# A change to a kernel

A Trainium2 kernel in Tile. Each change is traced through the code before it is run; then its result is given, and at the end why.

## The inputs

From the reference program:

~~~python
D_MODEL = 1024
BATCH = 1
SEQ = 512
DEPTH = 1
MIX_WIDTH = D_MODEL
MLSTM_WIDTH = D_MODEL // 2
MLSTM_HEADS = 4
MLSTM_HEAD_DIM = MLSTM_WIDTH // MLSTM_HEADS
CHUNK = 64
CONV_WIDTH = 4
POOL_WIDTH = MIX_WIDTH - MLSTM_WIDTH
POOL_WINDOWS = (2, 4, 8, 16)
POOL_GROUP = POOL_WIDTH // len(POOL_WINDOWS)
N_IN = 4 * MLSTM_WIDTH + 2 * MLSTM_HEADS + POOL_WIDTH
MEM_LEN = 256
XATTN_HEADS = 4
XATTN_HEAD_DIM = D_MODEL // XATTN_HEADS
N_EXPERTS = 16
N_GROUPS = 4
EXPERTS_PER_GROUP = N_EXPERTS // N_GROUPS
TOP_K = 2
D_EXPERT = D_MODEL // 4
MOE_BLOCK = 128
DEEPNORM_ALPHA = (2 * DEPTH) ** 0.25
DEEPNORM_BETA = (8 * DEPTH) ** -0.25
LN_EPS = 1e-5
GRID_W = 64
CTX_LEN = 256
N_MIXERS = 3
HY_ORDER = 2
HY_FILTER_WIDTH = 64
HY_EMB_DIM = 33
HY_INNER_MLPS = 2
HY_DECAY_TARGET = 1e-2
HY_SHORT_DECAY_PCT = 0.3
HY_LONG_DECAY_PCT = 1.5
RW_HEAD_DIM = 64
RW_HEADS = D_MODEL // RW_HEAD_DIM
RW_DECAY_LORA = max(32, int(round(1.8 * D_MODEL ** 0.5 / 32)) * 32)
RW_GN_EPS = 64e-5
def setup_inputs(seed=0):
    out = dict(first_inputs(seed))
    for name, value in second_inputs(seed + 1).items():
        if name != "x":
            out[name + "_2"] = value
    return out
def setup_inputs(seed=0):
    import zlib
    import numpy as np
    out = dict(_drawn_inputs(seed))
    spreads = {}
    factors = {'b_i': 64.0,
     'head_norm_g': 4.231,
     'router_bias': 2.877,
     'ln_moe_b': 2.857,
     'hy_b_in_2': 3.639,
     'hy_conv_b_2': 3.456,
     'hy_f_b1_2': 2.795,
     'hy_f_freq_2': 8.0,
     'hy_b_out_2': 3.732,
     'pool_scale': 3.311}
    for name, (base, spread) in spreads.items():
        noise = np.random.default_rng([zlib.crc32(name.encode()), seed]).standard_normal(out[name].shape)
        drawn = base * np.exp(spread * noise) if base else spread * noise
        out[name] = __import__('jax').numpy.asarray(drawn.astype(out[name].dtype))
    for name, factor in factors.items():
        out[name] = (out[name] * factor).astype(out[name].dtype)
    return out
~~~

## The kernel

This version passes the check below. Parts that the changes do not touch are left out, as marked.

~~~python
import math
from contextlib import contextmanager, nullcontext
import numpy as np
import concourse.bass as bass
import concourse.tile as tile
from concourse import mybir
F32 = mybir.dt.float32
F32R = mybir.dt.float32r
BF16 = mybir.dt.bfloat16
I32 = mybir.dt.int32
AF = mybir.ActivationFunctionType
ALU = mybir.AluOpType
AX = mybir.AxisListType
PSUM = bass.MemoryType.PSUM
DRAM = bass.MemoryType.DRAM
P = 128
S = 512
D = 1024
E = 16
NS = 64
CAP = 128
ALPHA = 2.0 ** 0.25
A1 = ()
DN = 4
TE = 13
A2 = (0,)
PERM = np.concatenate([np.arange(256), np.arange(511, 255, -1)])
def _cols(w, n=P):
    k, m = w.shape
    return w.reshape(k // P, P, m // n, n).transpose(2, 1, 0, 3)
def _rows(w, kk=2, n=512):
    k, m = w.shape
    return w.reshape(k // P // kk, kk, P, m // n, n).transpose(3, 0, 2, 1, 4).reshape(-1, P, kk, n)
def _pc(v):
    return v.reshape(-1, P).T
def _pad_cols(w, n):
    k, m = w.shape
    z = np.zeros((P, k // P, n), np.float32)
    z[:, :, :m] = w.reshape(k // P, P, m).transpose(1, 0, 2)
    return z
def _constants():
    c = {}
    c["ident"] = np.eye(P)
    c["tri"] = np.triu(np.ones((P, P)), 1)
    sg = np.zeros((P, 2, 4))
    sr = np.zeros((P, 16))
    for g in range(4):
        for h in range(4):
            sg[32 * g + h, 0, h] = 1
            sg[32 * g + 4 + h, 1, h] = 1
        for e in range(E):
            sr[32 * g + e, e] = 1
    c["sg"], c["sr"] = sg, sr
    sh = np.zeros((4, 4, P))
    for h in range(4):
        sh[h, h] = 1
    c["sh"] = sh
    pinv = np.zeros((P, 4, 16))
    for g, w in enumerate((2, 4, 8, 16)):
        pinv[:, g] = 1.0 / np.minimum(np.arange(1, 17), w)
    c["pinv"] = pinv
    rows, gw = S // 64, 64
    r = np.repeat(np.arange(rows), gw).astype(np.float64)
    q = np.tile(np.arange(gw), rows).astype(np.float64)
    om = 1.0 / (10000.0 ** (np.arange(256) / 256.0))
    place = np.concatenate([r == i for i in range(rows)] + [q == i for i in range(gw)] + [r >= 0]).reshape(-1, S)
    c["place"] = place[:, PERM].reshape(-1, 4, P)
    table = np.zeros((rows + gw, D))
    for n, m, o in ((rows, 0, 0), (gw, rows, 512)):
        a = np.arange(n)[:, None] * om
        table[m:m + n, o:o + 512] = np.concatenate([np.sin(a), np.cos(a)], 1)
    c["table"] = table
    j = np.arange(1, 257)
    tt = np.concatenate([j, 512 - j])
    tt[511] = 0
    f = np.linspace(1e-4, 15, 16).astype(np.float32).astype(np.float64)
    ang = f[None] * (2.0 * math.pi * tt / S)[:, None]
    c["feat"] = np.concatenate([(tt / (S - 1.0))[:, None], np.cos(ang), -np.sin(ang)], 1).T
    dl = np.abs(np.linspace(math.log(1e-2) / 1.5, math.log(1e-2) / 0.3, D))
    win = np.exp(-(tt / (S - 1.0))[:, None] * dl[None])
    win[511] = 0.0
    c["win"] = win.reshape(4, P, 2, 512).transpose(2, 1, 0, 3)
    fc = np.concatenate([np.arange(0, 512, 2), np.arange(1, 512, 2)]).astype(np.float64)
    fs = fc.copy()
# ... lines 85 to 108 left out
    eb[:, 2] = np.tile([4.0, 3.0, 2.0, 1.0], 4)
# ... lines 110 to 112 left out
def layout(i):
# ... lines 114 to 143 left out
    o["modb"] = g["mod_b_2"]
    o["wh"] = _cols(g["hy_w_in_2"][0])
    o["hbc"] = np.stack([_pc(g["hy_b_in_2"][0]), _pc(g["hy_conv_b_2"][0])]
                        + [_pc(g["hy_conv_w_2"][0, t]) for t in range(3)], 2)
    o["fw1"] = g["hy_f_w1_2"][0]
    o["fbq"] = np.stack([g["hy_f_b1_2"][0], g["hy_f_b2_2"][0, 0], g["hy_f_b2_2"][0, 1],
                         g["hy_f_freq_2"][0]], 1)
    o["fw2"] = g["hy_f_w2_2"][0].transpose(1, 0, 2)
    f3 = g["hy_f_w3_2"][0].reshape(64, 2, 2048)
    o["fw3"] = np.concatenate([f3, f3], 0)
    o["fbias"] = g["hy_f_bias_2"][0].reshape(1, 2048)
    o["who"] = _rows(g["hy_w_out_2"][0])
    o["rw2"] = _pad_cols(g["moe_router_2"][0], 32)
    w1 = g["moe_w1_2"][0].reshape(E, 8, P, 4, 512).transpose(0, 3, 2, 1, 4)
    w3 = g["moe_w3_2"][0].reshape(E, 8, P, 4, 512).transpose(0, 3, 2, 1, 4)
    o["w13"] = np.stack([w1[:, 0], w1[:, 1], w3[:, 0], w3[:, 1], w1[:, 2], w1[:, 3], w3[:, 2], w3[:, 3]], 1)
    o["w2"] = g["moe_w2_2"][0].reshape(E, 4, 4, P, D).transpose(0, 1, 3, 2, 4)
    return {k: np.ascontiguousarray(v, dtype=np.float32) for k, v in o.items()}
class Sp:
    def __init__(self, h, l):
        self.h, self.l = h, l
    def __getitem__(self, i):
        return Sp(self.h[i], self.l[i])
class Halves:
    def __init__(self, parts):
        self.parts = parts
    def __getitem__(self, i):
        return self.parts[i[1] // 4][(i[0], i[1] % 4) + tuple(i[2:])]
class Builder:
    def __init__(self, tc, T, out, dbg=None, upto=99):
        self.tc, self.nc, self.T, self.out = tc, tc.nc, T, out
        self.dbg, self.upto = dbg or {}, upto
        self.nev = 0
    def dump(self, name, ap):
        if name in self.dbg:
            self.nc.gpsimd.dma_start(self.dbg[name], ap)
    def cst(self, name, shape=None, src=None, eng=None):
        src = self.T[name] if src is None else src
        t = self.C.tile(list(src.shape) if shape is None else shape, F32, name="c_" + name, tag="c_" + name)
        (eng or self.nc.sync).dma_start(t, src)
        return t
    def mm(self, ps, a, b, first=True, last=True, skip=False):
        te = self.nc.tensor
        if isinstance(a, Sp):
            te.matmul(ps, a.h, b.h, start=first, stop=False, skip_group_check=skip)
            te.matmul(ps, a.h, b.l, start=False, stop=False, skip_group_check=skip)
            self.lastmm = te.matmul(ps, a.l, b.h, start=False, stop=last, skip_group_check=skip)
        else:
            te.matmul(ps, a, b, start=first, stop=last, skip_group_check=skip)
    def split(self, f, d, lo_eng=None, hi_eng=None):
        nc = self.nc
        if hi_eng is None:
            nc.scalar.activation(d.h, f, AF.Copy)
        else:
            hi_eng.tensor_copy(d.h, f)
        (lo_eng or nc.gpsimd).tensor_tensor(d.l, f, d.h.bitcast(F32), op=ALU.subtract)
        return d
    def evac_split(self, ps, d):
        self.evac = self.nc.scalar.activation(d.h, ps, AF.Copy)
        self.nc.vector.tensor_tensor(d.l, ps, d.h.bitcast(F32), op=ALU.subtract)
    def stage(self, src, eng=None):
        n = int(np.prod(src.shape[1:]))
        f = self.W.tile([P, 1024], F32, name="w", tag="w", bufs=self.nw)[:, :n]
        (eng or self.nc.sync).dma_start(f.rearrange("p (a b) -> p a b", b=src.shape[2]), src)
        return f
    def load_w(self, src, lo_eng=None, hi_eng=None, extra=None, eng=None, staged=None):
        f = self.stage(src, eng) if staged is None else staged
        n = f.shape[1]
        if extra is not None:
            t = extra
        else:
            self.nld += 1
            p = self.V if self.V and self.nld % 2 else self.W
            t = p.tile([P, 2, 1024], F32R, name="wh", tag="wh", bufs=3)
        r = lambda q: q[:, :n].rearrange("p (a b) -> p a b", b=src.shape[2])
        self.split(f, Sp(t[:, 0, :n], t[:, 1, :n]), lo_eng, hi_eng)
        return Sp(r(t[:, 0]), r(t[:, 1]))
    def load_f(self, src):
        return self.stage(src).rearrange("p (a b) -> p a b", b=src.shape[2])
    def psum(self, shape=None, name="ps"):
        return self.PS.tile(shape or [P, 512], F32, name=name, tag="ps", bufs=2)
    def psumt(self, name="pt"):
        return self.PS.tile([P, 512], F32, name=name, tag="pt", bufs=2)
    def psum2(self, name="pb"):
        return self.PS.tile([P, 2, 512], F32, name=name, tag="pb", bufs=2)
    def big(self, shape, dt=F32, name="A"):
        t = self.A.tile([P, 4128], dt, name=name, tag="A", bufs=self.na)
        n = int(np.prod(shape[1:]))
        v = t[:, :n]
        if len(shape) == 3:
            v = v.rearrange("p (a b) -> p a b", b=shape[2])
        elif len(shape) == 4:
            v = v.rearrange("p (a b c) -> p a b c", b=shape[2], c=shape[3])
        return v
    def bigsp(self, shape, name):
        return Sp(self.big(shape, F32R, name + "h"), self.big(shape, F32R, name + "l"))
    def wide(self, n=1024, name="wide"):
        return self.K.tile([P, 1024], F32, name=name, tag="row", bufs=self.nrow)[:, :n]
    def small(self, shape, name, dt=F32, bufs=4):
        return self.K.tile(shape, dt, name=name, tag=name, bufs=bufs)
    def work(self, n=512, dt=F32, name="wk"):
        t = self.K.tile([P, 520], dt, name=name, tag="wk", bufs=self.nwk)
        return t[:, :n]
    def rowbc(self, src_row, n=1024, eng=None):
        t = self.wide(n, "row")
        (eng or self.nc.sync).dma_start(t, src_row.to_broadcast([P, n]))
        return t
    def rsqrt(self, v, n, tag):
        y = self.small([P, n], tag + "y")
        self.lastpow = self.nc.gpsimd.tensor_tensor(y, v, self.mhalf[:, :n], op=ALU.pow)
        return y
    def ln_stats(self, r, eps):
        vec = self.nc.vector
        st = self.small([P, 2, 6], "lst")
        for h in range(2):
            vec.bn_stats(st[:, h], r[h] if isinstance(r, list) else r[:, h * 512:(h + 1) * 512])
        mv = self.small([P, 2], "lmv")
        vec.bn_aggr(mv, st.rearrange("p a b -> p (a b)"))
        ve = self.small([P, 1], "lve")
        vec.tensor_scalar(ve, mv[:, 1:2], eps, None, op0=ALU.add)
        return mv[:, 0:1], self.rsqrt(ve, 1, "l")
    def ln_stats_act(self, r, eps, junk):
        act, vec = self.nc.scalar, self.nc.vector
        s = self.small([P, 4], "lsa", bufs=2)
        act.activation(junk, r, AF.Copy, accum_out=s[:, 0:1])
        vec.tensor_scalar(s[:, 1:2], s[:, 0:1], 1.0 / D, None, op0=ALU.mult)
        vec.tensor_scalar(s[:, 2:3], s[:, 0:1], -1.0 / D, None, op0=ALU.mult)
        act.activation(junk, r, AF.Square, bias=s[:, 2:3], accum_out=s[:, 3:4])
        ve = self.small([P, 1], "lve")
        vec.tensor_scalar(ve, s[:, 3:4], 1.0 / D, eps, op0=ALU.mult, op1=ALU.add)
        return s[:, 1:2], self.rsqrt(ve, 1, "l")
    def ln_affine(self, r, eps, g, b, out=None, junk=None):
        vec = self.nc.vector
        mu, rs = self.ln_stats(r, eps) if junk is None else self.ln_stats_act(r, eps, junk)
        out = r if out is None else out
        vec.scalar_tensor_tensor(out, r, mu, g, op0=ALU.subtract, op1=ALU.mult)
        return vec.scalar_tensor_tensor(out, out, rs, b, op0=ALU.mult, op1=ALU.add)
    def ln_modulate(self, r, sc, sh, out, spread, sums=False):
        if not spread:
            return self.ln_affine(r, 1e-6, sc, sh, out=out, junk=out if sums else None)
        nc = self.nc
        mu, rs = self.ln_stats_act(r, 1e-6, out) if sums else self.ln_stats(r, 1e-6)
        nm = self.small([P, 1], "nmr")
        nc.vector.scalar_tensor_tensor(nm, mu, -1.0, rs, op0=ALU.mult, op1=ALU.mult)
        nc.scalar.activation(out, r, AF.Identity, bias=nm, scale=rs)
        nc.gpsimd.tensor_tensor(out, out, sc, op=ALU.mult)
        return nc.gpsimd.tensor_tensor(out, out, sh, op=ALU.add)
    def transpose_rows(self, src, j, d, scale=1.0):
        for h in range(2):
            ps = self.psumt()
            for k in range(4):
                c = (4 * h + k) * P
                self.turned = self.nc.tensor.transpose(ps[:, k * P:(k + 1) * P], src[:, c:c + P], self.ident)
            v = ps.rearrange("p (k t) -> p k t", t=P)
            t = slice(j * P, (j + 1) * P)
# ... lines 299 to 304 left out
    def phase(self, name):
        old = self.C
        with self.tc.tile_pool(name="ph" + name, bufs=1, side="right") as self.C:
            yield
        self.C = old
    def run(self):
        from contextlib import ExitStack
        tc, T = self.tc, self.T
        self.nw, self.nwh, self.na, self.nwk, self.nrow = 3, 6, 7, 5, 2
        with ExitStack() as st:
            self.C = st.enter_context(tc.tile_pool(name="C", bufs=1))
            self.K = st.enter_context(tc.tile_pool(name="K", bufs=2))
            self.A = st.enter_context(tc.tile_pool(name="A", bufs=1))
            self.PS = st.enter_context(tc.tile_pool(name="PS", bufs=2, space=PSUM))
            self.Z = st.enter_context(tc.tile_pool(name="Z", bufs=1))
            self.DR = st.enter_context(tc.tile_pool(name="DR", bufs=1, space=DRAM))
            self.setup()
            self.nw, self.nwf, self.V, self.nld = 3, 2, None, 0
            with ExitStack() as st:
                self.W = st.enter_context(tc.tile_pool(name="W", bufs=1))
                with self.phase("F"), tc.tile_pool(name="F", bufs=1) as self.F:
                    self.interleave((self.mixer(), 26), (self.filters(), 150))
                self.V = st.enter_context(tc.tile_pool(name="V", bufs=1))
# ... lines 328 to 355 left out
            if self.upto >= 6:
                with tc.tile_pool(name="W2", bufs=1, reuse_waits="tile") as self.W:
                    self.moe2(xr, hl, sv, af)
    def setup(self):
        nc = self.nc
        self.ident = self.cst("ident")
        self.ones = self.C.tile([P, P], F32, name="ones")
        nc.vector.memset(self.ones, 1.0)
        self.mhalf = self.C.tile([P, 4], F32, name="mhalf")
        nc.vector.memset(self.mhalf, -0.5)
        self.l1c = self.C.tile([P, 16], F32, name="l1c")
        self.hbc = self.cst("hbc")
        self.hw = self.C.tile([P, 24, 4], F32, name="hw")
    def interleave(self, *gens):
        live = [[g, 0.0, float(t)] for g, t in gens]
        while live:
            m = min(live, key=lambda q: q[1] / q[2])
            try:
                m[1] += next(m[0])
            except StopIteration:
                live.remove(m)
    def filters(self):
        nc, T = self.nc, self.T
        vec, act, pool, te = nc.vector, nc.scalar, nc.gpsimd, nc.tensor
        self.kd = self.DR.tile([2, 2, 4, P, 2, 512], F32, name="kd")
        self.kdb = self.DR.tile([2, 2, P, 512], F32, name="kdb")
# ... lines 382 to 409 left out
        ah = self.C.tile([P, 512], F32R, name="ah")
        act.activation(ah[:64], a, AF.Copy)
        vec.tensor_tensor(ah[64:], a, ah[:64].bitcast(F32), op=ALU.subtract)
        a0 = self.C.tile([64, 1], F32, name="a0")
        vec.tensor_copy(a0, a[:, 511:512])
        fkt = self.big([P, 2, 2, 1024], F32R, name="fk")
        for i in range(2):
            f = self.stage(T["fk"][:, 2 * i:2 * i + 2].rearrange("p f c k n -> p (f c) (k n)"))
            self.split(f, Sp(fkt[:, 0, i], fkt[:, 1, i]))
        v5 = lambda t: t.rearrange("p i (f c k n) -> p (i f) c k n", f=2, c=2, k=2)
        fk = Sp(v5(fkt[:, 0]), v5(fkt[:, 1]))
        kbt = self.C.tile([P, 2, 2, P], F32R, name="kb")
        kb = self.split(self.load_f(T["fkb"]), Sp(kbt[:, 0], kbt[:, 1]))
        yield 3
        fl = lambda t: t.rearrange("p a b -> p (a b)")
        for q in range(4):
            o, hf = q // 2, q % 2
            cols = slice(q * 512, (q + 1) * 512)
            bc = self.C.tile([P, 512], F32, name="bc")
            nc.sync.dma_start(bc, T["fbias"][:, cols].to_broadcast([P, 512]))
            h0 = self.C.tile([P, 512], F32, name="h0")
            for u in (1, 0):
# ... lines 432 to 440 left out
                wu = self.C.tile([P, 512], F32, name="wu", tag="fw", bufs=1)
                vec.tensor_tensor(wu, f3[:, 1], f3[:, 0], op=ALU.subtract if u else ALU.add)
                w3 = self.F.tile([P, 2, 512], F32R, name="w3", tag="w3", bufs=1)
# ... lines 444 to 460 left out
                yield 3
                if not u:
                    vec.tensor_tensor(sd[:, 0], sd[:, 0], sd[:, 1], op=ALU.max)
                    vec.tensor_tensor(sd[:, 0, 0:2], sd[:, 0, 0:2], sd[:, 0, 2:4], op=ALU.add)
# ... lines 465 to 494 left out
                if not u:
# ... lines 496 to 498 left out
                    ko = self.C.tile([P, 512], F32, name="kbo", tag="fw", bufs=1)
# ... lines 500 to 514 left out
    def ftile(self):
        return self.F.tile([P, 2, 512], F32, name="wf", tag="wf", bufs=self.nwf)
    def bigf(self, name):
        t = self.big([P, 2, 2048], F32R, name=name)
        v = lambda q: q.rearrange("p (a b c) -> p a b c", a=2, b=2)
        return Sp(v(t[:, 0]), v(t[:, 1]))
    def mixer(self):
        nc, T = self.nc, self.T
        vec, act, pool, te = nc.vector, nc.scalar, nc.gpsimd, nc.tensor
# ... lines 524 to 536 left out
        vec.tensor_scalar(hng, hng, 0.5, None, op0=ALU.mult)
# ... lines 538 to 543 left out
        mr = self.C.tile([4, 512], F32, name="mr")
        gc = self.C.tile([P, 4, 64], F32, name="gc")
        pv_ = {}
        def proj(src, name):
            w = self.load_w(src)
            p = self.psum(name=name)
            for k in range(8):
                self.mm(p, w[:, k], x[:, k], k == 0, k == 7)
            return p
# ... lines 553 to 577 left out
        def gates2(gn):
            p = self.psumt("pgt")
            for j in range(4):
                te.transpose(p[:, j * 64:(j + 1) * 64], gn[:, j * P:(j + 1) * P], self.ident[:64, :64])
            vec.tensor_copy(gc, p[:, :256].rearrange("p (j c) -> p j c", c=64))
        def proj_qk(u, h):
            p = proj(T["wqkvo"][4 * u + h], "pqk")
            z = self.work(520, name="z")
            vec.memset(z[:, 0:3], 0.0)
            act.activation(z[:, 3:515], p, AF.Copy)
            cw = conv[:, 4 * u + h]
            ac = self.work(name="ac")
            vec.tensor_scalar(ac, z[:, 0:512], cw[:, 0:1], None, op0=ALU.mult)
            for t in range(1, 4):
                vec.scalar_tensor_tensor(ac, z[:, t:t + 512], cw[:, t:t + 1], ac, op0=ALU.mult, op1=ALU.add)
            act.activation(qk[h % 2][u], ac, AF.Silu)
        def proj_v(h):
            p = proj(T["wqkvo"][8 + h], "pv")
            pv_[h] = self.work(name="vch")
            act.activation(pv_[h], p, AF.Copy)
        def proj_o(h):
            p = proj(T["wqkvo"][12 + h], "po")
            act.activation(sgt[h % 2], p, AF.Tanh, scale=0.5)
            vec.tensor_scalar(sgt[h % 2], sgt[h % 2], 1.0, hng[:, h:h + 1], op0=ALU.add, op1=ALU.mult)
        def head(h):
# ... lines 603 to 611 left out
            for i in range(4):
                n = S - i * P
                e = self.C.tile([P, n], F32, name=f"pp{i}", tag=f"pp{i}", bufs=1)
# ... lines 615 to 626 left out
            nv = self.C.tile([P, 4, 132], F32, name="nv", tag="nv", bufs=1)
# ... lines 628 to 660 left out
        def flip(m, p, s):
            for o, i in ((slice(0, 256), slice(0, 256)), (slice(256, 512), slice(511, 255, -1))):
                if len(s.shape) == 2 and s.shape[1] > 1:
                    vec.tensor_tensor(m[:, o], p[:, i], s[:, i], op=ALU.mult)
                else:
                    vec.tensor_scalar(m[:, o], p[:, i], s, None, op0=ALU.mult)
        def proj_u(g):
            p = proj(T["wu"][g], "pu")
            wnd = 2 << g
            u = self.work(name="u")
            act.activation(u, p, AF.Copy)
            s = u
            sp = 1
            while sp < wnd:
                s2 = self.work(name="s2")
                pool.tensor_tensor(s2[:, sp:], s[:, sp:], s[:, :S - sp], op=ALU.add)
                pool.tensor_copy(s2[:, :sp], s[:, :sp])
                s, sp = s2, 2 * sp
            pl = self.work(name="pl")
            vec.scalar_tensor_tensor(pl, s, 1.0 / wnd, u, op0=ALU.mult, op1=ALU.subtract)
            vec.tensor_tensor(s[:, :16], s[:, :16], pinv[:, g], op=ALU.mult)
            vec.tensor_tensor(pl[:, :16], s[:, :16], u[:, :16], op=ALU.subtract)
            pw = self.work(P, name="pw")
            nc.sync.dma_start(pw, T["pw"][:, g])
            return pw, pl
        def pool_out(g, pw, pl):
            p = self.psumt("ppm")
            self.mm(p, pw, pl)
            flip(mixed[:, 4 + g], p, psc[:, g:g + 1])
        def heads():
            for h in range(4):
                yield from head(h)
        hs, done = heads(), 0
        gn = gates()
        last = None
        for n in range(20):
            h, c = n // 4, n % 4
            if h < 4:
                (lambda: proj_v(h), lambda: proj_qk(0, h), lambda: proj_qk(1, h), lambda: proj_o(h))[c]()
            else:
                cur = (3 - c,) + proj_u(3 - c)
                if last:
                    pool_out(*last)
                last = cur
            yield 1
            if n == 1:
                gates2(gn)
            while done < 1.5 * (n + 1) - 4:
                next(hs, None)
                done += 1
                yield 0.2
        for _ in hs:
            yield 0.5
        pool_out(*last)
        self.dump("mixed", mixed)
    def mix_out(self, xr, x1):
        m, mixed = self.bigsp([P, 8, S], "mix"), self.mixed
        for j in range(4):
            t = slice(j * P, (j + 1) * P)
            self.split(mixed[:, :, t], m[:, :, t], (self.nc.vector, self.nc.gpsimd)[j % 2])
        self.proj_ln(m, self.T["wmix"], xr, 0, x1)
    def load_rows8(self, src, lo_eng=None):
        t = self.big([P, 2, 2, 1024], F32R, name="wx")
        return [[self.load_w(src[4 * n + k], lo_eng, extra=t[:, k] if n == 0 and k < 2 else None) for k in range(4)]
                for n in range(2)]
    def proj(self, a, w, j, name):
        pb = self.psum2(name)
        for n in range(2):
            for k in range(8):
                self.mm(pb[:, n], a[:, k, j * P:(j + 1) * P], w[n][k // 2][:, k % 2], k == 0, k == 7)
        return pb.rearrange("p a b -> p (a b)")
    def proj_ln(self, a, wsrc, xr, ln, d, xs=None):
        vec = self.nc.vector
        w = self.load_rows8(wsrc)
        if ln == 0:
            self.nc.sync.dma_start(xr, self.T["xr"])
        g = self.rowbc(self.T["lnr"][2 * ln:2 * ln + 1])
        b = self.rowbc(self.T["lnr"][2 * ln + 1:2 * ln + 2])
        for j in range(4):
            pb = self.proj(a, w, j, "pb")
            vec.scalar_tensor_tensor(xr[:, j], xr[:, j], ALPHA, pb, op0=ALU.mult, op1=ALU.add)
            self.last = self.ln_affine(xr[:, j], 1e-5, g, b)
            self.transpose_rows(xr[:, j], j, d)
            if xs is not None:
                self.split(xr[:, j], xs[:, j])
    def modulation(self):
        nc, T = self.nc, self.T
        vec, te = nc.vector, nc.tensor
        c = self.small([P, 8], "mc", bufs=1)
        nc.sync.dma_start(c, T["cT"])
        nc.scalar.activation(c, c, AF.Silu)
        self.md = self.DR.tile([6, 4, 256], F32, name="md")
        for i in range(6):
            acc = self.C.tile([P, D], F32, name="macc", tag="macc", bufs=1)
            for k in range(8):
                w = self.C.tile([P, D], F32, name="wm", tag="wm", bufs=2)
                nc.sync.dma_start(w, T["modw"][i, k])
                if k == 0:
                    vec.tensor_scalar(acc, w, c[:, :1], None, op0=ALU.mult)
                else:
                    vec.scalar_tensor_tensor(acc, w, c[:, k:k + 1], acc, op0=ALU.mult, op1=ALU.add)
                if k < 7:
                    yield
            b = self.wide(name="mb")[:1]
            nc.sync.dma_start(b, T["modb"][:, i * D:(i + 1) * D])
            p = self.psumt("pmd")[:, :256]
            for w, lhs in ((acc, self.ones[:, :32]), (b, self.ones[:1, :32])):
                for g in range(4):
                    te.matmul(p[32 * g:32 * g + 32], lhs, w[:, g * 256:(g + 1) * 256], start=w is acc, stop=w is b)
            r = self.work(256, name="ms")
            nc.scalar.activation(r, p, AF.Copy, bias=1.0 if i in (1, 2, 4, 5) else 0.0)
            for g in range(4):
                nc.sync.dma_start(self.md[i, g:g + 1], r[32 * g:32 * g + 1])
            yield
    def mdrow(self, i):
        return self.md[i].rearrange("g c -> (g c)")[None].to_broadcast([P, D])
    def modrow(self, i):
        return self.rowbc(self.mdrow(i))
    def attention(self, x):
        nc, T = self.nc, self.T
        vec, act, te = nc.vector, nc.scalar, nc.tensor
        mod = self.modulation()
        mt = self.big([P, 2, 2, 1024], F32R, name="mem")
        for i in range(2):
            f = self.stage(T["memT"][:, 4 * i:4 * i + 4])
            self.split(f, Sp(mt[:, 0, i], mt[:, 1, i]))
        r8 = lambda t: t.rearrange("p a (k m) -> p (a k) m", k=4)
        mem = Sp(r8(mt[:, 0]), r8(mt[:, 1]))
        kv = self.big([P, 2, 2048], name="kv")
        kT = kv[:, 0].rearrange("p (c m) -> p c m", m=256)
        vm = kv[:, 1].rearrange("p (j c) -> p j c", j=2)
        for ck in range(4):
            p = self.psum(name="pkm").rearrange("p (i m) -> p i m", i=2)
            for i in range(2):
                w = self.load_w(T["wk"][2 * ck + i])
                for k in range(8):
                    self.mm(p[:, i], w[:, k], mem[:, k], k == 0, k == 7)
# ... lines 798 to 801 left out
        for c in range(8):
            w = self.load_w(T["wq"][c])
            p = self.psum(name="pq")
            for k in range(8):
# ... lines 806 to 811 left out
        for it in range(8):
# ... lines 813 to 838 left out
            if it % 2:
                n, b = it // 4, (it // 2) % 2
                if b == 0:
                    wv = [self.load_w(T["wvv"][4 * n + kk]) for kk in range(4)]
                pv = self.psum(name="pvm")
                for k in range(8):
# ... lines 845 to 855 left out
    def moe1(self, xr, xT, xs):
        nc, T, tc = self.nc, self.T, self.tc
        vec, act, te, pool = nc.vector, nc.scalar, nc.tensor, nc.gpsimd
        sm = lambda sh, n, dt=F32: self.C.tile([P] + sh, dt, name=n)
        rw, sr, tri = self.cst("rw"), self.cst("sr"), self.cst("tri")
        gt4, eb, i128 = self.cst("gt4"), self.cst("eb"), self.cst("i128")
        rb = self.C.tile([P, 16], F32, name="rb")
# ... lines 863 to 867 left out
        self.yd = yd = self.DR.tile([E * CAP + 1, D], F32, name="yd")
# ... lines 869 to 882 left out
        vec.tensor_scalar(sc, sc, 1.0, None, op0=ALU.add)
# ... lines 884 to 901 left out
        vec.tensor_reduce(gx, gs, axis=AX.X, op=ALU.max)
        b4 = lambda a: a[:, :, None].to_broadcast([P, 4, 4])
        tt(gk, gs, b4(gx), op=ALU.is_equal)
        tt(gk, gk, eb[:, 2, :].rearrange("p (j g) -> p j g", g=4), op=ALU.mult)
        vec.tensor_reduce(gx, gk, axis=AX.X, op=ALU.max)
# ... lines 907 to 916 left out
        vec.tensor_reduce(cn, cm, axis=AX.X, op=ALU.add)
# ... lines 918 to 935 left out
        vec.tensor_reduce(gx, wt, axis=AX.X, op=ALU.add)
# ... lines 937 to 943 left out
        def rows_of(pr):
            oh = ohs[:, pr % 2].rearrange("p (j u c) -> p j u c", j=4, u=2)
            eq = tt(oh, i128[:, None, None, :].to_broadcast([P, 4, 2, CAP]),
                    sv[:, :, 2 * pr:2 * pr + 2, None].to_broadcast([P, 4, 2, CAP]), op=ALU.is_equal)
            return oh, self.big([P, 8, 2, 2 * CAP], F32R, name="xe"), pr, eq
        def gates(cur):
# ... lines 950 to 953 left out
            gr = self.C.tile([32, 256], F32, name="gr")
# ... lines 955 to 977 left out
        gather(cur, 0)
        gather(cur, 4)
        gt = gates(cur)
        ready = cur[3]
        for j in range(4):
            pool.tensor_scalar(xr[:, j], xr[:, j], ALPHA, None, op0=ALU.mult)
        over = sm([4, E], "over")
        ig = sm([2, 4], "ig", I32)
        def up(e, pair):
            xe = pair[1][:, :, :, (e % 2) * CAP:(e % 2 + 1) * CAP]
            w = []
            for i in range(4):
                with tc.issue_after(after[4 * e + i > 2].ins) if e < 2 else nullcontext():
                    w.append(self.load_w(T["wgu"][e, i], lo_eng=vec))
            p = self.psum(name="pgu")
            for k in range(8):
                self.mm(p, Sp(xe[:, k, 0], xe[:, k, 1]), w[k // 2][:, k % 2], k == 0, k == 7)
            hb = self.work(256, name="hb")
            act.activation(hb, p[:, :256], AF.Silu)
            tt(hb, hb, p[:, 256:], op=ALU.mult)
            return hb
        def turn(e, hb):
            pt = self.psum(name="pht2")
            for k in range(2):
                te.transpose(pt[:, k * P:(k + 1) * P], hb[:, k * P:(k + 1) * P], self.ident)
            ht = hts[:, e % 2].rearrange("p (a k s) -> p a k s", a=2, k=2)
            ht = Sp(ht[:, 0], ht[:, 1])
            self.evac_split(pt[:, :256].rearrange("p (k s) -> p k s", k=2), ht)
            return ht
        def down(e, ht, gate):
            t = self.big([P, 2, 2, 1024], F32R, name="wx") if e > 1 else [None] * 4
            w = [self.load_w(T["wd"][e, i], lo_eng=vec, extra=t[:, i] if e > 1 else None) for i in range(2)]
            pb = self.psum2("pye")
            for n in range(2):
                for k in range(2):
                    self.mm(pb[:, n], ht[:, k], w[k][:, 0, n * 512:(n + 1) * 512], k == 0, k == 1)
            o = self.wide(name="ye")
            act.activation(o, pb.rearrange("p a b -> p (a b)"), AF.Copy, scale=gate)
            nc.scalar.dma_start(yd[e * CAP:(e + 1) * CAP], o)
            return o
        def where():
            tr = sm([2, 4, E], "tr")
            vec.tensor_scalar(tr[:, 1], sv, float(CAP), None, op0=ALU.is_le)
            e16 = lambda r: eb[:, r][:, None].to_broadcast([P, 4, E])
            vec.scalar_tensor_tensor(tr[:, 0], sv, -1.0, e16(0), op0=ALU.add, op1=ALU.add)
            tt(tr[:, 0], tr[:, 0], tr[:, 1], op=ALU.mult)
            tt(over, wt, tr[:, 1], op=ALU.mult)
            tt(over, wt, over, op=ALU.subtract)
            sb = sm([2, 4, E], "sb")
            tt(sb[:, 0], mk, e16(1), op=ALU.mult)
            vec.tensor_reduce(gx, sb[:, 0], axis=AX.X, op=ALU.max)
            tt(sb[:, 1], sb[:, 0], gx[:, :, None].to_broadcast([P, 4, E]), op=ALU.is_equal)
            tt(sb[:, 0], mk, sb[:, 1], op=ALU.subtract)
            pk = sm([2, 4], "pk")
            for u in range(2):
                tt(sb[:, u], tr[:, 0], sb[:, u], op=ALU.mult)
            vec.tensor_reduce(pk, sb, axis=AX.X, op=ALU.add)
            vec.tensor_scalar(ig, pk, float(E * CAP), None, op0=ALU.add)
        hb = nxt = None
        after = self.last, ready
        for e in range(E + 1):
            u = e % 2
            if nxt and u == 0 and e < E:
                cur, gt, nxt = nxt, gn, None
            if e < E:
                h2 = up(e, cur)
            if e == 0:
                where()
                ov = self.big([P, 3584], name="ov")
                vec.memset(ov[:, :1], 0.0)
                pq = self.psum2("pq")
                vec.memset(pq[:, 0, :1], 0.0)
                with tc.If(nc.values_load(cint[0:1, 0:1], min_val=0, max_val=S) > CAP):
                    self.overflow(xr, xT, over, ov, pq)
            if u == 0 and e + 2 < E:
                nxt = rows_of(e // 2 + 1)
                gn = gates(nxt)
            if hb is not None:
                ht = turn(e - 1, hb)
            if nxt:
                gather(nxt, 4 * u)
            if hb is not None:
                o = down(e - 1, ht, gate)
            hb, gate = h2, gt[u]
            if e == TE:
                t = self.big([P, 5 * 512], name="table")
                place, table, three = t[:73, :512].rearrange("p (j t) -> p j t", j=4), t[:73, 512:1536], t[:65, 1536:]
                nc.gpsimd.dma_start(place, T["place"])
                nc.gpsimd.dma_start(table[:72], T["table"])
                nc.gpsimd.dma_start(table[72:73], T["lnr"][5:6])
                for i, src in enumerate((T["lnr"][4:5], self.mdrow(1)[:1], self.mdrow(0)[:1])):
                    nc.gpsimd.dma_start(three[32 * i:32 * i + 1], src)
                tables = place, table, three
        self.early = [self.load_w(T["wh"][c], vec) for c in range(2)]
        return ig, tables
    def overflow(self, xr, xT, over, ov, pq):
        nc, T = self.nc, self.T
        vec, act, te = nc.vector, nc.scalar, nc.tensor
        w = ov[:, :1024].rearrange("p (k n) -> p k n", k=2)
        wd = ov[:, 1024:3072].rearrange("p (k n) -> p k n", k=2)
        hb, ht = ov[:, 3072:3328], ov[:, 3328:3584]
        for e in range(E):
            nc.sync.dma_start(wd, T["wd"][e].rearrange("k p a n -> p (k a) n"))
            for jj in (0, 2):
                for i in range(4):
                    nc.sync.dma_start(w, T["wgu"][e, i])
                    for j in (jj, jj + 1):
                        for k in range(2):
                            self.mm(pq[:, j % 2], xT[:, 2 * i + k, j * P:(j + 1) * P], w[:, k],
                                    i + k == 0, i + k == 4)
                for j in (jj, jj + 1):
                    p = pq[:, j % 2]
                    act.activation(hb, p[:, :256], AF.Silu)
                    vec.tensor_tensor(hb, hb, p[:, 256:], op=ALU.mult)
                    vec.tensor_scalar(hb, hb, over[:, j, e:e + 1], None, op0=ALU.mult)
                    for k in range(2):
                        te.transpose(p[:, k * P:(k + 1) * P], hb[:, k * P:(k + 1) * P], self.ident)
                    act.activation(ht, p[:, :256], AF.Copy)
                    for n in range(2):
                        c = slice(n * 512, (n + 1) * 512)
                        for k in range(2):
                            self.mm(p, ht[:, k * P:(k + 1) * P], wd[:, k, c], k == 0, k == 1)
                        vec.tensor_tensor(xr[:, j, c], xr[:, j, c], p, op=ALU.add)
    def combine(self, xr, ig, tables):
        nc, T = self.nc, self.T
        vec, act, pool = nc.vector, nc.scalar, nc.gpsimd
        place, table, three = tables
        rows = self.big([P, 3, D], name="rows3")
        pe = self.big([P, 4, D], name="pe")
        one = lambda i: (self.ones[32 * i:32 * i + 1], three[32 * i:32 * i + 1], rows[:, i])
        where = lambda j: (place[:, j], table, pe[:, j])
        done = []
        def spread(a, b, o):
            p = self.psum2("prw")
            for n in range(2):
                nc.tensor.matmul(p[:, n], a, b[:, n * 512:(n + 1) * 512])
            done.append(act.activation(o, p.rearrange("p a b -> p (a b)"), AF.Copy))
        with self.tc.issue_after(self.lastmm.ins):
            for t in (one(0), where(0), one(1), one(2), where(1)):
                spread(*t)
        g, sc, sh = (rows[:, i] for i in range(3))
        ys = self.big([P, 4, D], name="ys")
        prev = None
        for j in range(4):
            for u, o in enumerate((xr, ys)):
                with self.tc.issue_after(prev.ins) if prev else nullcontext():
                    prev = pool.indirect_dma_start(
                        out=o[:, j], out_offset=None, in_=self.yd,
                        in_offset=bass.IndirectOffsetOnAxis(ap=ig[:, u, j:j + 1], axis=0),
                        compute_op=(ALU.add, ALU.bypass)[u])
        hl = self.bigsp([P, 8, S], "hl")
        def norms(j):
            vec.tensor_tensor(xr[:, j], xr[:, j], ys[:, j], op=ALU.add)
            last.append(self.ln_affine(xr[:, j], 1e-5, g, pe[:, j]))
            mo = self.wide(name="mo")
            last.append(self.ln_modulate(xr[:, j], sc, sh, mo, False))
            return mo
# ... lines 1135 to 1152 left out
    def hyena_first(self, hl, loads):
        q = [self.psum(name="phy") for _ in range(2)]
        for _ in range(2):
            t = self.psum2("phy2")
            q += [t[:, 0], t[:, 1]]
        ws, ins = self.early, [i.ins for i in (self.evac, self.lastpow)]
        fs = []
        with self.tc.issue_after(loads.ins):
            fs = [self.stage(self.T["wh"][c], self.nc.scalar) for c in range(2, 5)]
        with self.tc.issue_after(ins[0]), self.tc.issue_after(ins[1]):
            ws += [self.load_w(self.T["wh"][c], eng=self.nc.scalar, staged=f)
                   for c, f in zip(range(2, 6), fs + [None])]
        for w, p in zip(ws, q):
# ... lines 1166 to 1168 left out
    def hyena(self, hl, first):
        nc, T = self.nc, self.T
        vec, act, te, pool = nc.vector, nc.scalar, nc.tensor, nc.gpsimd
# ... lines 1172 to 1177 left out
        def rows_v(c, f):
            pt = self.psumt("pef")
            for b in range(4):
                te.transpose(pt[:, b * P:(b + 1) * P], f[:, b * P:(b + 1) * P], self.ident)
            s = slice((c % 4) * P, (c % 4 + 1) * P)
            q = eo[c // 4]
            self.evac_split(pt.rearrange("p (b c) -> p b c", b=4), Sp(q[:, 0, :, s], q[:, 1, :, s]))
        def rows_x1(c, o):
            pt = self.psumt("px1")
            for b in range(4):
                te.transpose(pt[:, b * P:(b + 1) * P], o[:, b * P:(b + 1) * P], self.ident)
            act.activation(x1T[:, :, (c - 8) * P:(c - 7) * P], pt.rearrange("p (b c) -> p b c", b=4), AF.Copy)
        def ring(pool=None):
            return (pool or self.W).tile([P, 2, 1024], F32R, name="wh", tag="wh", bufs=3)
        def const(n, f, t, a):
            v = self.split(self.stage(T[n][:, f]), Sp(t[:, 0], t[:, 1]), vec)
            r = lambda q: q.rearrange("p (b c) -> p b c", b=a)
            return Sp(r(v.h), r(v.l))
        for c in range(24):
# ... lines 1197 to 1200 left out
            else:
                if c == 20:
                    df = [const("df", f, ring(self.V), 2)
                          for f in range(2)]
                w = self.load_w(T["wh"][c], extra=ring() if c >= 20 else None)
                p = self.psum(name="phy")
                for k in range(8):
# ... lines 1208 to 1224 left out
            if c < 8:
# ... lines 1226 to 1229 left out
                tt(f[:, 256:], o[:, :256], o[:, 256:], op=ALU.subtract)
                late = lambda c=c, f=f: rows_v(c, f)
            elif c < 16:
                late = lambda c=c, o=o: rows_x1(c, o)
        t = self.big([P, 2, 2, 1024], F32R, name="di")
        di = [const("di", f, t[:, f], 4) for f in range(2)]
        src = {}
        acc = {}
        z2 = []
        wo = []
        def forward(o, hf, ft):
# ... lines 1241 to 1247 left out
            for f in range(2):
                p = (self.psum, self.psumt)[ft % 2](name=f"px{f}")
                for k in range(2):
                    self.mm(p, df[f][:, k, ft * P:(ft + 1) * P], src[o, hf][:, 2 * f + k], k == 0, k == 1)
                xs.append(p)
            t = [self.C.tile([P, 512], F32, name=f"sp{i}", tag="sp", bufs=6) for i in range(4)]
            pt = ring().rearrange("p i (a c) -> p i a c", a=2)
            for i, (a, b, op) in enumerate(((kr, ki, ALU.add), (ki, kb, ALU.subtract))):
                tt(t[2 * i], xs[i], (kr, kb)[i], op=ALU.mult)
# ... lines 1257 to 1260 left out
        def low(r):
            for i in range(2):
                tt(r[2][:, i, 1], r[i], r[2][:, i, 0].bitcast(F32), op=ALU.subtract)
            return [Sp(r[2][:, i, 0], r[2][:, i, 1]) for i in range(2)]
        def inverse(o, hf, ft, pr):
# ... lines 1266 to 1272 left out
            else:
                for c in range(4):
                    for f in range(2):
                        self.mm(a[c // 2][:, c % 2, f * 256:(f + 1) * 256], pr[f][:, c * P:(c + 1) * P],
                                di[f][:, ft], ft == 0 and f == 0, ft == 3 and f == 1, skip=True)
        def middle(hf):
            a, s = acc[0, hf], slice(hf * 512, hf * 512 + 512)
# ... lines 1280 to 1283 left out
            q = self.big([P, 2, 4, 512], F32R, name="e2")
            src[1, hf] = d = Sp(q[:, 0], q[:, 1])
            def half(b):
                p, m = slice(b, None, 2), x1T[:, b::2, s]
                tt(e[:, b], h[:, b], h[:, 2 + b], op=ALU.add)
                pool.tensor_tensor(e[:, 2 + b], h[:, b], h[:, 2 + b], op=ALU.subtract)
                tt(e[:, p], e[:, p], m, op=ALU.mult)
                pool.tensor_tensor(h[:, b], e[:, b], e[:, 2 + b], op=ALU.add)
                tt(h[:, 2 + b], e[:, b], e[:, 2 + b], op=ALU.subtract)
                self.split(h[:, p], Sp(d.h[:, p], d.l[:, p]), vec)
# ... lines 1294 to 1303 left out
            def half(c2):
                if hf:
                    y, ob = a[c2], self.work(name="ob").rearrange("p (c t) -> p c t", c=2)
                    act.activation(ob, y[:, :, 256:], AF.Copy)
                else:
                    y, ob = t[:, c2], t[:, c2, :, 256:]
                zc = self.wide(name="zc").rearrange("p (c t) -> p c t", c=2)
                tt(zc[:, :, :256], y[:, :, :256], ob, op=ALU.add)
                tt(zc[:, :, 256:], y[:, :, :256], ob, op=ALU.subtract)
                (vec if hf else pool).tensor_tensor(zc, zc, x2[:, 4 * hf + 2 * c2:4 * hf + 2 * c2 + 2], op=ALU.mult)
                self.split(zc, z2[hf][:, 2 * c2:2 * c2 + 2], vec)
            for i in range(2):
                half(i)
        for hf in range(2):
            src[0, hf] = Sp(eo[hf][:, 0], eo[hf][:, 1])
        steps = [(o, hf, ft) for o in range(2) for hf in range(2) for ft in range(4)]
        raw, prs = {}, {}
        for n in range(len(steps) + 2):
            if n in (10, 12, 14):
                if not wo:
                    t = self.big([P, 2, 2, 1024], F32R, name="wx")
                    t = [t[:, 0], t[:, 1], ring(self.V)]
                wo.append(self.load_w(T["who"][len(wo)], vec, extra=t[len(wo)]))
            if n < len(steps):
                raw[n] = forward(*steps[n])
            if 1 <= n <= len(steps):
                prs[n - 1] = low(raw.pop(n - 1))
            if n >= 2:
                o, hf, ft = steps[n - 2]
                inverse(o, hf, ft, prs.pop(n - 2))
                if ft == 3:
                    (middle, final)[o](hf)
        wo += [self.load_w(T["who"][i], vec, extra=ring((self.V, self.W)[i % 2])) for i in range(3, 8)]
        return Halves(z2), [wo[:4], wo[4:]]
    def route2(self, xr, z2, w):
        nc, T = self.nc, self.T
        vec, act, te, pool = nc.vector, nc.scalar, nc.tensor, nc.gpsimd
# ... lines 1341 to 1351 left out
        aff = self.Z.tile([P, 4, E], F32, name="aff")
        sv = self.Z.tile([P, 4, E], F32, name="sv")
        at = self.C.tile([E, 3, S], F32, name="at")
# ... lines 1355 to 1358 left out
        def product(j, k0):
            if k0 == 0:
                if j < 2:
                    pbs[j] = [(self.psum, self.psumt)[j](name="pho") for _ in range(2)]
                else:
                    t = self.psum2("pho")
                    pbs[j] = [t[:, 0], t[:, 1]]
            for n in range(2):
                for k in range(k0, k0 + 4):
                    self.mm(pbs[j][n], z2[:, k, j * P:(j + 1) * P], w[n][k // 2][:, k % 2], k == 0, k == 7)
        def norms(j):
            for n in range(2):
                c = slice(n * 512, (n + 1) * 512)
                tt(hl[:, j, c], pbs[j][n], g2[:, c], op=ALU.mult)
                tt(xr[:, j, c], xr[:, j, c], hl[:, j, c], op=ALU.add)
            self.ln_affine(xr[:, j], 1e-5, g, b, junk=hl[:, j] if j in A1 else None)
            self.ln_modulate(xr[:, j], sc, sh, hl[:, j], j < 1, j in A2)
# ... lines 1376 to 1394 left out
        def columns(j):
            pt = self.psumt("pat")[:E, :P]
            te.transpose(pt, aff[:, j], self.ident)
            if j < 2:
                act.activation(at[:, 0, j * P:(j + 1) * P], pt, AF.Copy)
            else:
                n = 768 - j * P
                vec.tensor_copy(at[:, 0, n - P:n], pt[:, ::-1])
# ... lines 1403 to 1416 left out
        m8 = self.C.tile([E, 8], F32, name="m8")
# ... lines 1418 to 1430 left out
    def moe2(self, xr, hl, sv, aff):
        nc, T, tc = self.nc, self.T, self.tc
        vec, act, te, pool = nc.vector, nc.scalar, nc.tensor, nc.gpsimd
        tt = vec.tensor_tensor
        i64 = self.W.tile([P, NS], F32, name="i64", tag="i64")
        nc.sync.dma_start(i64, T["i128"][:, :NS])
        m5 = self.W.tile([P, 512], F32, name="m5", tag="m5")
# ... lines 1438 to 1440 left out
        def last_rows():
            for i in range(2):
                p = self.psum2("prw")
                for n in range(2):
                    r = self.W.tile([P, 512], F32, name="rw", tag="xe", bufs=2)[:1]
                    nc.sync.dma_start(r, T["lnr"][8 + i:9 + i, n * 512:(n + 1) * 512])
                    te.matmul(p[:, n], self.ones[:1], r)
                act.activation(gb[i].rearrange("p (a b) -> p a b", a=2), p, AF.Copy)
        ring = [self.big([P, 2, 2048], name="ra") for _ in range(5)]
        ring += [self.W.tile([P, 2, 2048], F32, name="r", tag="r", bufs=2) for _ in range(2)]
        ring = [t[:, i] for t in ring for i in range(2)]
        ring += [self.W.tile([P, 2048], F32, name="r1", tag="r1")]
        at = [0]
        def piece(src):
            t = ring[at[0] % len(ring)].rearrange("p (a b) -> p a b", b=src.shape[2])
            at[0] += 1
            nc.sync.dma_start(t, src)
            return t
        def gather(e):
            oh = self.W.tile([P, 4, NS], F32, name="oh", tag="oh", bufs=2)
# ... lines 1461 to 1472 left out
            xe = self.W.tile([P, 2, 4, NS], F32, name="xe", tag="xe", bufs=2)
# ... lines 1474 to 1476 left out
        for e in range(E):
            ht = self.W.tile([P, 8, P], F32, name="ht", tag="ht", bufs=2)
# ... lines 1479 to 1501 left out
            ct = self.W.tile([P, 512], F32, name="ct", tag="ct", bufs=2)
# ... lines 1503 to 1515 left out
            yt = self.W.tile([P, 512], F32, name="yt", tag="yt", bufs=2)
# ... lines 1517 to 1525 left out
            for j in range(4):
                pb = pbs[j]
                if e == E - 1 and j == 3:
                    for n in range(2):
                        te.matmul(pb[n], self.ident, xr[:, 3, n * 512:(n + 1) * 512], start=True, stop=False)
                if pb is None:
                    t = self.psum2("pcb")
                    pb = [t[:, n] for n in range(2)]
# ... lines 1534 to 1546 left out
def kernel(**inputs):
# ... lines 1548 to 1551 left out
    T = {n[3:]: nc.dram_tensor(n, a.shape, F32, kind="ExternalInput").ap() for n, a in arrays.items()}
    out = nc.dram_tensor("out_0", (P, 4, D), F32, kind="ExternalOutput").ap()
# ... lines 1554 to 1561 left out
~~~

## The check

Each version is built for the chip and then run in the instruction-level simulator with its race detector on. The run must end, and the outputs must be finite and agree with the reference within bounds. A version can fail by a data race, a semaphore race, a deadlock, NaN or inf, wrong values, a read of memory that it has not written, or a refusal by the build. The simulator fills memory that was never written with NaN and refuses most reads of bytes that still belong to an earlier tile. Tile gives a tile its slot at its first write; tiles of one tag take their slots in the order in which the code first writes them, while other ready work may be reordered; a deadlock over slots is found when the kernel is built.

## Change 1, to the kernel above

~~~diff
--- before.py
+++ after.py
@@ -23,6 +23,7 @@
 A1 = ()
 DN = 4
 TE = 13
+EA = 3
 A2 = (0,)
 PERM = np.concatenate([np.arange(256), np.arange(511, 255, -1)])
 def _cols(w, n=P):
@@ -203,7 +204,11 @@
         self.nc.vector.tensor_tensor(d.l, ps, d.h.bitcast(F32), op=ALU.subtract)
     def stage(self, src, eng=None):
         n = int(np.prod(src.shape[1:]))
-        f = self.W.tile([P, 1024], F32, name="w", tag="w", bufs=self.nw)[:, :n]
+        self.ns = getattr(self, "ns", 0) + 1
+        if getattr(self, "xst", None) is not None and self.ns % 4 == 0:
+            f = self.xst.tile([P, 1024], F32, name="w", tag="wS", bufs=1)[:, :n]
+        else:
+            f = self.W.tile([P, 1024], F32, name="w", tag="w", bufs=self.nw)[:, :n]
         (eng or self.nc.sync).dma_start(f.rearrange("p (a b) -> p a b", b=src.shape[2]), src)
         return f
     def load_w(self, src, lo_eng=None, hi_eng=None, extra=None, eng=None, staged=None):
@@ -719,10 +724,12 @@
             t = slice(j * P, (j + 1) * P)
             self.split(mixed[:, :, t], m[:, :, t], (self.nc.vector, self.nc.gpsimd)[j % 2])
         self.proj_ln(m, self.T["wmix"], xr, 0, x1)
-    def load_rows8(self, src, lo_eng=None):
+    def load_rows8(self, src, lo_eng=None, early=0):
+        ring = lambda: self.W.tile([P, 2, 1024], F32R, name="wh", tag="wh", bufs=3)
+        w = [self.load_w(src[i], lo_eng, extra=ring()) for i in range(early)]
         t = self.big([P, 2, 2, 1024], F32R, name="wx")
-        return [[self.load_w(src[4 * n + k], lo_eng, extra=t[:, k] if n == 0 and k < 2 else None) for k in range(4)]
-                for n in range(2)]
+        w += [self.load_w(src[i], lo_eng, extra=t[:, i - early] if i < early + 2 else None) for i in range(early, 8)]
+        return [w[:4], w[4:]]
     def proj(self, a, w, j, name):
         pb = self.psum2(name)
         for n in range(2):
@@ -731,7 +738,7 @@
         return pb.rearrange("p a b -> p (a b)")
     def proj_ln(self, a, wsrc, xr, ln, d, xs=None):
         vec = self.nc.vector
-        w = self.load_rows8(wsrc)
+        w = self.load_rows8(wsrc, vec, 0 if ln else EA)
         if ln == 0:
             self.nc.sync.dma_start(xr, self.T["xr"])
         g = self.rowbc(self.T["lnr"][2 * ln:2 * ln + 1])
@@ -1033,6 +1040,7 @@
                 tt(sb[:, u], tr[:, 0], sb[:, u], op=ALU.mult)
             vec.tensor_reduce(pk, sb, axis=AX.X, op=ALU.add)
             vec.tensor_scalar(ig, pk, float(E * CAP), None, op0=ALU.add)
+        self.xst = self.C
         hb = nxt = None
         after = self.last, ready
         for e in range(E + 1):
@@ -1068,6 +1076,7 @@
                 for i, src in enumerate((T["lnr"][4:5], self.mdrow(1)[:1], self.mdrow(0)[:1])):
                     nc.gpsimd.dma_start(three[32 * i:32 * i + 1], src)
                 tables = place, table, three
+        self.xst = None
         self.early = [self.load_w(T["wh"][c], vec) for c in range(2)]
         return ig, tables
     def overflow(self, xr, xT, over, ov, pq):
~~~

### Trace

Step 1. The diff in order.
- `EA = 3` is a new module constant.
- `stage` counts calls in `self.ns`. When `self.xst` is set, every fourth call takes a `[P, 1024]` F32 tile of tag `wS`, `bufs=1` (4096 bytes a partition), from that pool instead of tag `w` in `self.W`.
- `load_rows8` gains `early`. That many pieces go into tiles from a lambda on `self.W`, tag `wh`, `bufs=3`. The `wx` tile then holds pieces `early` and `early + 1`, and the rest go through `load_w` with no `extra`.
- `proj_ln` passes `vec` as `lo_eng`, and `early` as 0 for nonzero `ln` and 3 for `ln == 0`.
- `moe1` sets `self.xst = self.C` before the expert loop and `None` after it.

Step 2. The `stage` counter. `getattr(self, "ns", 0) + 1` is defined on the first call, and `getattr(self, "xst", None)` gives None before `moe1`. Up to the expert loop every call therefore still reaches `self.W`. Both branches produce `f` as a 2-D slice of n columns, and `n` is at most 1024 for the printed sources (`wgu` and `wd` pieces: 2 x 512 and 1 x 1024). The shapes agree.

Step 3. Who reads a `wS` tile? In `up`, `load_w(T["wgu"][e, i], lo_eng=vec)` stages and at once calls `self.split(f, ...)`, which reads `f` on ScalarE and VectorE. The slot is released by those two reads. Calls 4, 8, 12 and so on each wait for the previous split. Can that form a cycle for e < 2, where `issue_after` adds edges to `self.last` or `ready`? Each of those two instructions is traced before the loop and reads no `wS` tile, so the edges point backwards only. The splits also need a `wh` slot, which earlier matmuls free, as with tag `w`. No loop arises there.

Step 4. Does a `wS` tile outlive `self.C`? `self.xst = None` stands before `self.early = [...]`, so the pieces handed on to `hyena_first` are staged in `self.W`. `overflow` loads by plain `dma_start` into `ov` and never calls `stage`. Nothing printed reads a `wS` tile after the loop. Its 4096 bytes fall in the phase pool of `moe1`; the total there cannot be formed, because lines of `moe1` and the pool nesting of `run` are left out.

Step 5. `lo_eng=vec` in `proj_ln`. The low half becomes `vec.tensor_tensor(d.l, f, d.h.bitcast(F32), op=ALU.subtract)`. All three operands are SBUF and span 128 partitions from partition 0, so both inputs start in one quadrant. The Trainium skill's VectorE page ties its cross-quadrant hang to inputs that start in different quadrants, which is not the case. The values are unchanged.

Step 6. Index order in the new `load_rows8`. For `early = 0`: pieces 0 and 1 take `t[:, 0]` and `t[:, 1]`, pieces 2 to 7 take default rings, and the return is `[w[:4], w[4:]]`. This equals the old placement of piece `4 * n + k`. For `early = 3`: pieces 0, 1, 2 use the lambda, pieces 3 and 4 use `t[:, 0]` and `t[:, 1]`, and pieces 5, 6, 7 have `extra=None`. Every index names the right weight, so the arithmetic is sound if it runs.

Step 7. Which slots do pieces 5, 6 and 7 take? `load_w` runs `self.nld += 1` and `p = self.V if self.V and self.nld % 2 else self.W`, then `p.tile(..., tag="wh", bufs=3)`. The lambda path has `extra` set and does not touch `nld`. Three consecutive values of `nld` are either odd, even, odd (V, W, V) or even, odd, even (W, V, W). Depending on the parity, one or two of the three land in `self.W`.

Step 8. Count of `wh` tiles in `self.W` for the `ln == 0` call.
- Pieces 0, 1, 2: three tiles, so all three slots are taken.
- Pieces 5 to 7: at least one more, a fourth, with `bufs=3`.

Before the change the count was six default tiles alternating, three in V and three in W, which filled both rings exactly. Could V be None at that call? Then the old code would have put six live tiles into three W slots, which the loop in step 9 would also have stopped, so the passing kernel had V open. If it were None now, the W count would be six, which is worse. The call site is in left-out lines of `run`, but either state of V gives four or more tiles.

Step 9. Can an early tile be freed before the fourth W tile is written? Its slot is given at its first write, the `activation(d.h, f, AF.Copy)` of its split. That write needs the release of piece 0, 1 or 2, and release depends on all accessors of that tile. The accessors are in `proj`: `w[n][k // 2][:, k % 2]`, called for j = 0, 1, 2, 3.
- j = 0, n = 0 reads pieces 0 to 3; n = 1 reads pieces 4 to 7, the blocked one among them.
- j = 3, n = 0 reads piece 0 for the last time.

So piece 0 is released only after the j = 3 matmuls.

Step 10. Might the scheduler run the n = 0 matmuls of j = 3 ahead of the blocked n = 1 of j = 0? Each `proj` takes `self.psum2(name)`, tag `pb`, `bufs=2`. Trips j = 0 and j = 1 hold the two slots. Trip j = 2 needs the `pb` of j = 0 or of j = 1 released, which needs the `scalar_tensor_tensor` reading all of that `pb`, including the half written by n = 1. That half needs pieces 4 to 7. Trip j = 3 is therefore behind the n = 1 of j = 0 or of j = 1 by a real dependency, whatever the reordering. The circle is closed: split of the fourth W tile -> release of an early tile -> j = 3 matmuls -> evacuation of j = 0 or j = 1 -> n = 1 of that trip -> split of the fourth W tile. The parity changes only which of pieces 5, 6, 7 is blocked, and `mm` reads both `b.h` and `b.l` from it.

Step 11. Other `load_rows8` callers. With `early` 0 the six default tiles split 3 and 3 whatever the parity. The `nld` value after the mixer projection shifts by three, and the later set of six, two in `self.early` and four in `hyena_first`, also alternates evenly. No second fault appears there.

Step 12. Weighing. The `wS` staging closes by the immediate split and by `self.xst = None`. Its space in `moe1` stays unproven but gives no ground for a refusal. The slot cycle in the `ln == 0` projection holds on every schedule: four or more live `wh` tiles need three slots of `self.W`. The forecast is that the build finds a deadlock over slots while scheduling the mixer's output projection.

Verdict before the run: it deadlocks (chance of passing: 3 in 100).

### Result

The version deadlocked.

~~~text
DeadlockException: Deadlock detected!
Tile wh_2033 (needed by I-2034, InstActivation from kernel.py::197) is waiting for a slot of tag 'wh' (without tag= or offset=, a tile's tag is its name) of pool 'W' (bufs=3); all of that tag's slots are held by wh_2002, wh_2007, wh_2012.
Tile pb_2196 (needed by I-2197, InstMatmult from kernel.py::189) is waiting for a slot of tag 'pb' (without tag= or offset=, a tile's tag is its name) of pool 'PS' (bufs=2); all of that tag's slots are held by pb_2046, pb_2121.
Tile w_2360 (needed by I-2361, InstDMACopy from kernel.py::212) is waiting for a slot of tag 'w' (without tag= or offset=, a tile's tag is its name) of pool 'W' (bufs=3); all of that tag's slots are held by w_2031, w_2350, w_2354.
Tile mb_2568 (needed by I-2569, InstDMACopy from kernel.py::772) is waiting for a slot of tag 'row' of pool 'K' (bufs=2); all of that tag's slots are held by row_2042, row_2044.
Tile wm_2652 (needed by I-2653, InstDMACopy from kernel.py::764) is waiting for a slot of tag 'wm' (without tag= or offset=, a tile's tag is its name) of pool 'phT' (bufs=2); all of that tag's slots are held by wm_2586, wm_2649.
Tile macc_2585 (needed by I-2588, InstTensorScalarPtr from kernel.py::766) is waiting for a slot of tag 'macc' (without tag= or offset=, a tile's tag is its name) of pool 'phT' (bufs=1); all of that tag's slots are held by macc_2423.
If the tiles on a line above must be live at the same time, raise bufs= for their tag or give some of them another tag.
  line 1563, in kernel: with tile.TileContext(nc) as tc:
~~~

## Trying a fix

Steps 8 to 10 found this circle: wh_2002, wh_2007 and wh_2012 are the early pieces in W, wh_2033 is the fourth W tile, and pb_2046 and pb_2121 are the first two trips' products, behind which pb_2196 waits. Pieces 5 to 7 must all use V.

~~~diff
--- before.py
+++ after.py
@@ -726,8 +726,9 @@
         self.proj_ln(m, self.T["wmix"], xr, 0, x1)
     def load_rows8(self, src, lo_eng=None, early=0):
-        ring = lambda: self.W.tile([P, 2, 1024], F32R, name="wh", tag="wh", bufs=3)
+        ring = lambda pool=None: (pool or self.W).tile([P, 2, 1024], F32R, name="wh", tag="wh", bufs=3)
         w = [self.load_w(src[i], lo_eng, extra=ring()) for i in range(early)]
         t = self.big([P, 2, 2, 1024], F32R, name="wx")
-        w += [self.load_w(src[i], lo_eng, extra=t[:, i - early] if i < early + 2 else None) for i in range(early, 8)]
+        w += [self.load_w(src[i], lo_eng, extra=t[:, i - early] if i < early + 2 else ring(self.V) if early else None)
+              for i in range(early, 8)]
         return [w[:4], w[4:]]
     def proj(self, a, w, j, name):
~~~

The eight live pieces now take three slots of W, two halves of wx and three slots of V, which fits exactly. Later alternation keeps its old parity, since nld now advances by zero instead of six. V is likely open and empty at the call. The deadlock may have hidden a fault in the wS staging. Passing is likelier than not. Chance of passing: 80 in 100.

The patched version passed the check.

The run confirms the repair in the simulator only, since the patched version was not run on a chip; it also settles what the try guessed from left-out lines, that `self.V` is open, and that the `wS` tile fits. It cures the fault, keeps every part of the change and adds no explicit ordering edge. `ring(self.V)` suits `early` 3 alone: a smaller nonzero `EA` would need more than three slots of V, and a larger one more than three of W.

## Why change 1 failed

Live tiles of one tag in one pool must not exceed `bufs`; the message and `bufs=3` in the code give the rule. In the passing kernel six default pieces alternated between V and W, three in each, and the two others lay in `wx`, so neither ring was asked for a fourth.

On a chip. The build stops while the instructions are being ordered, so no program exists and nothing reaches a chip.

The trace in hindsight. The forecast was right, and for the real cause. Steps 7 to 10 decided it. Step 3 has one false phrase: "Calls 4, 8, 12 and so on". The counter starts at the first `stage` call, so only multiples of four reached inside the expert loop take `wS`. Step 4's space total rested on left-out lines; the patched version, which passed, shows that it fits. No second fault showed.

To carry over. When tiles of an alternating ring are moved to one fixed pool, recount per pool, for both parities of the counter, how many tiles of the tag are live until the last loop trip that reads them, and compare with `bufs`.
